# A change to a kernel

A Trainium2 kernel in raw Bass. Each change is traced through the code before it is run; then its result is given, and at the end why.

## The inputs

From the reference program:

~~~python
D_MODEL = 1024
BATCH = 1
SEQ = 512
DEPTH = 1
DEC_BATCH = 1
DEC_SEQ = 64
PAST_LEN = 256
CHUNK = 64
GLA_HEADS = 4
GLA_DK = 64
GLA_DV = 128
GLA_LOWRANK = 16
GLA_TAU = 16.0
GLA_BLOCK = 16
ATT_HEADS = 8
ATT_KV_HEADS = 2
ATT_HD = 64
IDX_HEADS = 4
IDX_DIM = 64
TOPK_MAX = 256
D_FF = 2816
EPS = 1e-6
GLA_QK = GLA_HEADS * GLA_DK
GLA_V = GLA_HEADS * GLA_DV
ATT_Q = ATT_HEADS * ATT_HD
ATT_KV = ATT_KV_HEADS * ATT_HD
MIX_WIDTH = GLA_V + ATT_Q
IN_WIDTH = 2 * GLA_QK + GLA_V + GLA_LOWRANK + GLA_V + ATT_Q + 2 * ATT_KV + IDX_HEADS * IDX_DIM + IDX_DIM + IDX_HEADS
kernel_name = 'hybrid_gla_dsa_macaron_stream_step'
_drawn_inputs = setup_inputs
def setup_inputs(seed: int = 0) -> dict:
    key = jax.random.key(seed)
    ks = iter(jax.random.split(key, 40))
    f32 = jnp.float32
    def nrm(shape, scale):
        return jax.random.normal(next(ks), shape, f32) * scale
    def gain(shape):
        return 1.0 + 0.02 * jax.random.normal(next(ks), shape, f32)
    D = D_MODEL
    return {
        'x_prompt': nrm((BATCH, SEQ, D), 1.0),
        'x_sample': nrm((DEC_BATCH, DEC_SEQ, D), 1.0),
        'c_prompt': nrm((BATCH, D), 1.0),
        'c_sample': nrm((DEC_BATCH, D), 1.0),
        'cache_k': nrm((DEPTH, DEC_BATCH, PAST_LEN, ATT_KV_HEADS, ATT_HD), 1.0),
        'cache_v': nrm((DEPTH, DEC_BATCH, PAST_LEN, ATT_KV_HEADS, ATT_HD), 1.0),
        'cache_idx_k': nrm((DEPTH, DEC_BATCH, PAST_LEN, IDX_DIM), 1.0),
        'state_gla': nrm((DEPTH, DEC_BATCH, GLA_HEADS, GLA_DK, GLA_DV), 0.5),
        'w_ada': nrm((DEPTH, D, 9 * D), 0.5 * D ** -0.5),
        'b_ada': nrm((DEPTH, 9 * D), 0.02),
        'g_ffn1': gain((DEPTH, D)),
        'w1_gate': nrm((DEPTH, D, D_FF), D ** -0.5),
        'w1_up': nrm((DEPTH, D, D_FF), D ** -0.5),
        'w1_down': nrm((DEPTH, D_FF, D), D_FF ** -0.5),
        'g_mix': gain((DEPTH, D)),
        'w_in': nrm((DEPTH, D, IN_WIDTH), D ** -0.5),
        'w_a2': nrm((DEPTH, GLA_LOWRANK, GLA_QK), GLA_LOWRANK ** -0.5),
        'b_a': nrm((DEPTH, GLA_QK), 0.1),
        'g_gla': gain((DEPTH, GLA_DV)),
        'g_q': gain((DEPTH, ATT_HD)),
        'g_k': gain((DEPTH, ATT_HD)),
        'w_out': nrm((DEPTH, MIX_WIDTH, D), MIX_WIDTH ** -0.5),
        'g_ffn2': gain((DEPTH, D)),
        'w2_gate': nrm((DEPTH, D, D_FF), D ** -0.5),
        'w2_up': nrm((DEPTH, D, D_FF), D ** -0.5),
        'w2_down': nrm((DEPTH, D_FF, D), D_FF ** -0.5),
        'g_out': gain((DEPTH, D)),
    }
def setup_inputs(seed=0):
    import zlib
    import numpy as np
    out = dict(_drawn_inputs(seed))
    spreads = {}
    factors = {'cache_k': 23.844,
     'state_gla': 3.783,
     'g_ffn1': 8.0,
     'g_gla': 179.603,
     'g_q': 200.0,
     'g_k': 25.048,
     'g_ffn2': 22.531,
     'g_out': 21.742,
     'cache_v': 8.0,
     'cache_idx_k': 6.005}
    for name, (base, spread) in spreads.items():
        noise = np.random.default_rng([zlib.crc32(name.encode()), seed]).standard_normal(out[name].shape)
        drawn = base * np.exp(spread * noise) if base else spread * noise
        out[name] = __import__('jax').numpy.asarray(drawn.astype(out[name].dtype))
    for name, factor in factors.items():
        out[name] = (out[name] * factor).astype(out[name].dtype)
    return out
~~~

## The kernel

This version passes the check below. Parts that the changes do not touch are left out, as marked.

~~~python
from contextlib import ExitStack
import numpy as np
import concourse.bass as bass
from concourse import mybir
ALU = mybir.AluOpType
ACT = mybir.ActivationFunctionType
F32 = mybir.dt.float32
F32R = mybir.dt.float32r
I32 = mybir.dt.int32
P = 128
D = 1024
KD = D // P
DFF = 2816
NF = DFF // P
NPROMPT = 512
NSAMPLE = 64
T = NPROMPT + NSAMPLE
HALF = T // 2
PAST = 256
LSAMPLE = PAST + NSAMPLE
CREDIT = 2
LAG = 4
SPARE = 2
GLA_HEADS, GLA_DK, GLA_DV, LOWRANK = 4, 64, 128, 16
CHUNK, NCHUNK = 64, T // 64
# ... lines 26 to 32 left out
TOPK_PROMPT = min(256, NPROMPT // 4)
# ... lines 34 to 38 left out
NZ = 21
# ... lines 40 to 45 left out
TILES = [(P * i, P, P * (i + 1), TOPK_PROMPT // 8) for i in range(4)] + [(NPROMPT, NSAMPLE, LSAMPLE, TOPK_SAMPLE // 8)]
# ... lines 47 to 56 left out
def program(nc, I, O):
    with ExitStack() as ctx:
        at = [-(-nc.sbuf_base // 64) * 64]
        def place(name, shape, dt=F32, offset=None):
            size = 4 * int(np.prod(shape[1:]))
            if offset is None:
                offset = at[0]
                at[0] += -(-size // 32) * 32
            return nc.alloc_sbuf_tensor_at(name, list(shape), dt, offset=offset)
        x = place("x", [P, KD, T])
# ... lines 67 to 73 stand in the diff
        sumsq = place("sumsq", [P, T])
        rstd = place("rstd", [P, T])
        tmp_a = place("tmp_a", [P, 2, T])
        tmp_b = place("tmp_b", [P, 2, T])
        cond_at = at[0]
        cond_all = place("cond_all", [P, 2, D])
        raw = place("raw", [P, 2, KD, P])
        w_hi = place("w_hi", [P, 2, KD, P], F32R)
        w_lo = place("w_lo", [P, 2, KD, P], F32R)
# ... lines 83 to 85 left out
        h_hi = place("h_hi", [P, KD, T + 2], F32R)
        h_lo = place("h_lo", [P, KD, T + 2], F32R)
        g_at = at[0]
        g_hi = place("g_hi", [P, NF, T], F32R)
        g_lo = place("g_lo", [P, NF, T], F32R)
# ... lines 91 to 138 left out
        mixed_lo = [place(f"mixed_lo{k}", [P, T], F32R, offset=where) for k, where in enumerate(
# ... lines 140 to 151 left out
        acc = ctx.enter_context(nc.psum_tensor("acc", [P, 4, 512], F32))
        aux = ctx.enter_context(nc.psum_tensor("aux", [P, 4, 512], F32))
        def sem(name):
            return ctx.enter_context(nc.semaphore(name))
        def accumulator(b):
            return acc[:, 2 * b:2 * b + 2, 0:HALF]
        def wide(b):
            return aux[:, 2 * b:2 * b + 2, 0:HALF]
        def qk_square(j):
            return (tmp_a[:, 0, :], tmp_a[:, 1, :], tmp_b[:, 0, :], tmp_b[:, 1, :], sumsq[:, :])[j]
# ... lines 162 to 168 stand in the diff
            return mixed_hi[:, k, :]
        def mix_lo(k):
            return mixed_lo[k][:, :]
        def halves(ap):
            return ap.rearrange("p (a n) -> p a n", a=2)
        small_in, x_in, mixer_in = sem("small_in"), sem("x_in"), sem("mixer_in")
        units_in = [sem(f"units_in{n}") for n in range(KD)]
        scond_zero, cond_in, cond_row_in, row_made, row_kept, last_square = (
            sem(n) for n in ("scond_zero", "cond_in", "cond_row_in", "row_made", "row_kept", "last_square"))
        raw_in = [sem(f"raw_in{n}") for n in range(2)]
        ada_in = [sem(f"ada_in{n}") for n in range(2)]
        rounded, split, used = sem("rounded"), sem("split"), sem("used")
# ... lines 181 to 183 left out
        shift_column, xs_rounded, xs_ready, late_used, late_out = (
            sem(n) for n in ("shift_column", "xs_rounded", "xs_ready", "late_used", "late_out"))
        consts_ready, sq_ready, sumsq_ready, ss_ready, rms_ready, rstd_ready, scaled, shifted, h_ready = (
            sem(n) for n in ("consts_ready", "sq_ready", "sumsq_ready", "ss_ready", "rms_ready", "rstd_ready",
                             "scaled", "shifted", "h_ready"))
        silu_ready, g_full, g_rounded, g_ready, x_part, x_added, square_made = (
            sem(n) for n in ("silu_ready", "g_full", "g_rounded", "g_ready", "x_part", "x_added", "square_made"))
# ... lines 191 to 214 left out
        FFN1, DOWN1, Z0, WOUT, FFN2, DOWN2 = np.cumsum([0, 2 * NF, 4 * KD, NZ, KD, 2 * NF]).tolist()
# ... lines 216 to 249 left out
        def _(sp):
# ... lines 251 to 253 left out
            def load_pair(p):
                for j in range(2):
                    sp.wait_ge(ada_step, p * 4 + (2 * j - 2 + SPARE))
# ... lines 257 to 283 left out
            sp.dma_start(gains[:, :, :], I["gains"]).then_inc(small_in, 16)
# ... lines 285 to 295 left out
            sp.wait_ge(used, Z0 + CREDIT)
# ... lines 297 to 328 left out
        def _(pool):
            pool.sem_inc(split, CREDIT)
# ... lines 331 to 350 left out
            def paired(first, count):
                with pool.Fori(0, count // 2) as i:
                    for s in range(2):
                        low_half(i * 2 + (first + s), (first + s) % 2)
# ... lines 355 to 360 left out
            pool.wait_ge(z_ready, NZ + SPARE)
# ... lines 362 to 369 left out
            for i in POOL_SCALED:
# ... lines 371 to 373 left out
                pool.tensor_tensor(o, o, gla_root[:, i, :].rearrange("p (h o) -> p h o", o=1).to_broadcast([P, GLA_HEADS, GLA_DV]),
                                   ALU.mult).then_inc(gla_pool_scaled, 1)
            paired(WOUT + 2, KD)
            ahead(FFN2, DOWN2, 0)
            pool.wait_ge(rstd_ready, 8)
            for n, k in enumerate(Y_POOL):
                pool.wait_ge(y_gained, n + 1)
                pool.tensor_tensor(y[:, k, :], y[:, k, :], rstd[:, :], ALU.mult).then_inc(y_pool_ready, 1)
        @block.scalar
        def _(act):
            steps = [0]
            for s in (z_ready, silu_ready):
                act.sem_inc(s, SPARE)
# ... lines 387 to 390 left out
            def round_unit(n, u, slot, nk=KD):
                act.wait_ge(raw_in[slot], n)
                act.wait_ge(used, u + 1)
                act.activation(w_hi[:, slot, 0:nk, :], raw[:, slot, 0:nk, :], ACT.Copy).then_inc(rounded, 1)
            def round_next(u, nk=KD):
                round_unit(16 * (u // 2 + 1), u, u % 2, nk)
            def rms(n):
                for half in range(2):
                    act.wait_ge(ss_ready, 2 * n + half + 1)
                    act.activation(rstd[:, HALF * half:HALF * (half + 1)], aux[:, half, 0:HALF], ACT.Sqrt, bias=eps,
                                   scale=1.0 / D).then_inc(rms_ready, 1)
            def unnormed(n, d):
                act.wait_ge(mod_ready, n)
                act.wait_ge(x_added, KD * (n - 1) + d + 1 + SPARE)
                for sample, cols in enumerate((slice(0, NPROMPT), slice(NPROMPT, T))):
                    ins = act.activation(h_hi[:, d, cols], x[:, d, cols], ACT.Copy, scale=mod[:, KD * (3 * n + 1) + d, sample:sample + 1])
                ins.then_inc(xs_rounded, 1)
            def last_squares(n):
                act.wait_ge(x_added, KD * n + SPARE)
                act.wait_ge(sumsq_ready, (KD - 1) * (n + 1) - 1 + SPARE)
# ... lines 411 to 416 stand in the diff
                    last_squares(n)
                    unnormed(n, KD - 1)
                rms(n)
# ... lines 420 to 425 stand in the diff
                            act.wait_ge(row_made, row + 1)
                            act.activation(start_row[:, row % 2, :], aux[:, 2 + row % 2, :], ACT.Copy).then_inc(row_kept, 1)
# ... lines 428 to 440 stand in the diff
                    ins.then_inc(shifted, 1)
            def ffn(n, first, down_first, next_size):
                done = NF * (n - 1)
                def silu(f):
# ... lines 445 to 466 stand in the diff
                        if s % 2 == 0:
                            silu(i * 2 + s // 2)
                for s in range(4):
                    round_next(down_first - 2 + s, KD if s < 2 else DOWN_PARTS[s % 2][1])
                    if s % 2 == 0:
                        silu(NF - 2 + s // 2)
                if n == 1:
                    for u in range(4 * KD - 2):
                        round_next(down_first + 2 + u, DOWN_PARTS[u % 2][1])
                        if u % 4 == 3:
                            unnormed(1, u // 4)
                else:
                    with act.Fori(0, KD // 2 - 1) as i:
# ... lines 480 to 482 left out
                    for q in range(6):
                        round_next(down_first + 4 * KD - 6 + q, DOWN_PARTS[q % 2][1])
                for s in range(2 if next_size else 0):
                    round_next(down_first + 4 * KD + s, next_size)
            act.wait_ge(cond_in, 16)
            act.wait_ge(scond_zero, 1)
            act.activation(scond[:, :, 0:2], cond[:, :, :], ACT.Silu).then_inc(cond_ready, 1)
            act.wait_ge(consts_ready, 2)
            for k in range(KD):
                act.wait_ge(x_in, 16)
                if k >= 2:
                    act.wait_ge(sumsq_ready, k - 1 + SPARE)
                if k < KD - 1:
                    act.activation(tmp_b[:, k % 2, :], x[:, k, :], ACT.Square).then_inc(sq_ready, 1)
                else:
                    for half in range(2):
                        cols = slice(HALF * half, HALF * (half + 1))
                        act.activation(tmp_b[:, 1, cols], x[:, k, cols], ACT.Square).then_inc(last_square, 1)
            norm(0, 0)
            act.wait_ge(cond_row_in, 16)
            act.activation(cond_all[:, :, :], cond_all[:, :, :], ACT.Silu).then_inc(cond_all_ready, 1)
            ffn(1, FFN1, DOWN1, KD)
            norm(1, 3 * KD)
            def kept_late(j):
                act.wait_ge(late_out, j + 1)
                for sample, cols in enumerate((slice(0, NPROMPT), slice(NPROMPT, T))):
                    ins = act.activation(z[:, j, cols], z[:, j, cols], ACT.Identity, bias=from_shift[:, j, sample:sample + 1])
                ins.then_inc(z_ready, 1)
            def kept_beside(j):
                act.wait_ge(used, Z0 + 2 + j + 1 + CREDIT)
                if j == 0:
                    act.activation(halves(z[HD:P, TWIN, :]), aux[0:HD, 0:2, 0:HALF], ACT.Copy)
                act.activation(halves(z[:, 2 + j, :]), wide(j), ACT.Copy).then_inc(z_ready, 1)
            def index_weights():
                act.wait_ge(iw_made, 1)
                act.activation(iw[:, 0:3, :], aux[:, 0, 0:96].rearrange("p (i n) -> p i n", i=3), ACT.Copy,
                               scale=(IDX_HEADS * HD) ** -0.5)
                act.activation(iw[0:NSAMPLE, 3, :], aux[0:NSAMPLE, 0, 96:128], ACT.Copy,
                               scale=(IDX_HEADS * HD) ** -0.5).then_inc(iw_ready, 1)
            def positive_logits(m):
# ... lines 523 to 526 left out
                act.activation(tmp_a[0:nq, m % 2, 0:nk], aux[0:nq, 1 + m % 3, 0:nk], ACT.Relu).then_inc(relu_ready, 1)
# ... lines 528 to 550 left out
            def values_by_token():
                act.wait_ge(v_turned, 1)
                act.activation(v_prompt[:, :, :], aux[:, 0, :].rearrange("p (i n) -> p i n", i=4), ACT.Copy).then_inc(v_ready, 1)
                act.activation(v_sample[0:NSAMPLE, 2, :], aux[0:NSAMPLE, 1, 0:P], ACT.Copy).then_inc(v_ready, 1)
# ... lines 555 to 558 left out
            def exponential(m):
# ... lines 560 to 565 left out
                act.activation(prob(m)[0:nq, 0:nk], prob(m)[0:nq, 0:nk], ACT.Exp, scale=-1.0,
                               bias=least[0:nq, m % 4:m % 4 + 1],
# ... lines 568 to 626 left out
            for u in range(4, NZ):
# ... lines 628 to 630 left out
                act.wait_ge(used, Z0 + u + 1 + CREDIT)
                act.activation(halves(z[:, u, :]), accumulator(u % 2),
                               ACT.Silu if GR <= u < GR + 4 else ACT.Copy).then_inc(z_ready, 1)
                between(u, 3)
            def kept_values(i):
                _, nt, _, _ = TILES[i]
                act.wait_ge(v_made, i + 1)
                act.activation(v_tok[0:nt, i, :], acc[0:nt, 0, :], ACT.Copy).then_inc(v_kept, 1)
            def kept_keys(i):
                _, nt, _, _ = TILES[i]
                act.wait_ge(k_made, i + 1)
                act.activation(k_tok[0:nt, i, :], acc[0:nt, 1, 0:2 * P], ACT.Copy).then_inc(k_kept, 1)
            def gla_out(i):
                _, nt, _, _ = TILES[i]
                act.wait_ge(inter_made, i + 1)
                act.activation(o_tok[0:nt, i, :].rearrange("p (b n) -> p b n", b=2), acc[0:nt, 0:2, 0:2 * P], ACT.Copy).then_inc(o_ready, 1)
# ... lines 647 to 659 left out
            for p in range(BESIDE_Z, PAIRS + 2):
                first, second = gla_steps(p)
                pair_begun(p)
                for s in first:
                    gla_step(s)
                pair_ended(p)
                if p == PAIRS - 1:
                    act.preload_act_table(ACT.Sqrt)
# ... lines 668 to 678 left out
            for d in range(KD):
                round_next(WOUT + 2 + d)
                if d < KD - 1:
                    unnormed(2, d)
            norm(2, 6 * KD)
            ffn(2, FFN2, DOWN2, 0)
            act.preload_act_table(ACT.Sqrt)
            rms(3)
            for k in Y_POOL:
                act.activation(y[:, k, :], x[:, k, :], ACT.Copy, scale=gains[:, 3, k:k + 1]).then_inc(y_gained, 1)
            for half in range(2):
                act.wait_ge(rstd_ready, 6 + half + 1)
                act.activation(aux[:, 2 + half, 0:HALF], rstd[:, HALF * half:HALF * (half + 1)], ACT.Copy).then_inc(rstd_kept, 1)
        @block.tensor
        def _(pe):
            pe.sem_inc(used, CREDIT)
            def product(u, slot, b, operand_hi, operand_lo, ks, first=True, last=True):
                pe.wait_ge(split, u + (1 + CREDIT))
                for n, k in enumerate(ks):
                    for m, (w, a) in enumerate(((w_hi, operand_hi), (w_hi, operand_lo), (w_lo, operand_hi))):
                        for half in range(2):
                            ins = pe.matmul(acc[:, 2 * b + half, 0:HALF], w[:, slot, n, :],
                                            a(k)[:, HALF * half:HALF * (half + 1)],
                                            start=first and n == 0 and m == 0, stop=last and n == len(ks) - 1 and m == 2)
                ins.then_inc(used, 1)
            def product_pair(u, arrived, before, hi, lo, place=acc, order=tuple(range(KD)), beside=None):
                for step in range(KD + LAG):
                    if beside and step == 3:
                        beside()
                    for b, at_k in ((0, step), (1, step - LAG)):
                        if not 0 <= at_k < KD:
                            continue
                        if at_k == 0:
                            pe.wait_ge(split, u + b + 1 + CREDIT)
                        if b == 0:
                            pe.wait_ge(arrived, before + at_k + 1)
                        k = order[at_k]
                        for m, (w, a) in enumerate(((w_hi, hi), (w_hi, lo), (w_lo, hi))):
                            for half in range(2):
                                ins = pe.matmul(place[:, 2 * b + half, 0:HALF], w[:, (u + b) % 2, k, :], a(k)[:, HALF * half:HALF * (half + 1)],
# ... lines 719 to 725 stand in the diff
                            continue
                        if k == 0:
# ... lines 728 to 744 stand in the diff
                for half in range(2):
                    pe.matmul(aux[:, half, 0:HALF], ones[:, :], sumsq[:, HALF * half:HALF * (half + 1)],
                              start=True, stop=False)
                for half in range(2):
                    pe.wait_ge(last_square, 2 * n + 1 + half)
                    pe.matmul(aux[:, half, 0:HALF], ones[:, :], tmp_b[:, 1, HALF * half:HALF * (half + 1)],
                              start=False, stop=True).then_inc(ss_ready, 1)
            def ffn(n, first, down_first):
                done = NF * (n - 1)
                def hidden(f):
                    pe.wait_ge(silu_ready, f + (done + SPARE))
                    product(f * 2 + first, first % 2, 0, tokens(h_hi), tokens(h_lo), range(KD))
                    pe.wait_ge(g_full, f + (done + SPARE))
                    product(f * 2 + (first + 1), (first + 1) % 2, 1, tokens(h_hi), tokens(h_lo), range(KD))
                pe.wait_ge(silu_ready, done + SPARE)
                pe.wait_ge(g_full, done + SPARE)
                if n == 1:
# ... lines 762 to 770 stand in the diff
                    pe.wait_ge(g_full if j else silu_ready, NF * n + SPARE)
                    for q, (k0, nk) in enumerate(DOWN_PARTS):
                        if j == 0:
                            pe.wait_ge(g_ready, NF * (n - 1) + k0 + nk + SPARE)
                        product(down_first + 4 * j + q, (down_first + q) % 2, j, tokens(g_hi), tokens(g_lo), range(k0, k0 + nk), q == 0, q == 3)
                with pe.Fori(1, KD // 2) as i:
                    for j in range(2):
                        pe.wait_ge(x_added, i * 2 + (2 * KD * (n - 1) + j - 1 + SPARE))
                        for q, (k0, nk) in enumerate(DOWN_PARTS):
                            product(i * 8 + (down_first + 4 * j + q), (down_first + q) % 2, j, tokens(g_hi), tokens(g_lo), range(k0, k0 + nk),
# ... lines 781 to 784 left out
            def start_columns(n):
                pe.wait_ge(row_kept, n + 1)
                pe.wait_ge(small_in, 48)
                pe.wait_ge(rms_ready, 2)
                if n >= 2:
                    pe.wait_ge(shift_ready, n - 1)
                for u in range(4):
                    ins = pe.matmul(aux[:, n % 2, 2 * u:2 * u + 2], start_row[:, n % 2, P * u:P * u + P], start_sum_of[:, :],
                                    start=True, stop=True)
                ins.then_inc(start_sum, 1)
            def start_rows(n):
                if n >= 2:
                    pe.wait_ge(row_kept, n - 1)
                for k in range(KD):
                    if k % (KD // 2) == 0:
                        pe.wait_ge(units_in[2 * n + k // (KD // 2)], 16)
                    group = slice(GROUP * (k % 4), GROUP * (k % 4) + GROUP)
                    ins = pe.matmul(aux[group, 2 + n % 2, :], scond[:, k, :], ada_units[:, n, k, :],
# ... lines 803 to 816 left out
            unnormed_pair(1, Z0)
            product_pair(Z0 + 2, h_ready, KD, tokens(h_hi), tokens(h_lo), aux)
            def index_weights():
                pe.wait_ge(z_ready, 4 + SPARE)
                pe.wait_ge(mixer_in, MIXER_LOADS)
                for n, (t0, nq, _, _) in enumerate(TILES[1:]):
                    ins = pe.transpose(aux[0:nq, 0, 32 * n:32 * n + 32], z[GA_ROW:GA_ROW + 32, GA, t0:t0 + nq],
# ... lines 824 to 842 left out
            def values_by_token():
                pe.wait_ge(z_ready, AV + 1 + SPARE)
# ... lines 845 to 847 left out
                pe.transpose(aux[0:NSAMPLE, 1, 0:P], z[:, AV, NPROMPT:T], ident).then_inc(v_turned, 1)
# ... lines 849 to 864 left out
            def pair_scores(p):
# ... lines 866 to 873 left out
                for kv in range(KV_HEADS):
                    rows = slice(HD * kv, HD * kv + HD)
                    keys = kT_sample[rows, :] if ti == SAMPLE else z[rows, AK, 0:nk]
                    pe.matmul(aux[0:nq, kv, 0:nk], z[rows, AQ + r, t0:t0 + nq], keys, start=True, stop=True).then_inc(s_made, 1)
# ... lines 878 to 891 left out
            def weigh(p):
# ... lines 893 to 898 left out
                last = -(-nk // P) - 1
# ... lines 900 to 950 left out
            for u in range(4, NZ):
                if u < 6:
                    pe.wait_ge(late_out, u - 3)
                else:
                    pe.wait_ge(z_ready, u - 1 + SPARE)
                pe.wait_ge(split, Z0 + u + 1 + CREDIT)
                for q in range(4):
# ... lines 958 to 963 left out
                    if q == 3:
                        ins.then_inc(used, 1)
# ... lines 966 to 995 left out
            def additions(i):
# ... lines 997 to 999 left out
                for n in chunks_of(i):
                    tokens = slice(CHUNK * (n % 2), CHUNK * (n % 2) + CHUNK)
# ... lines 1002 to 1060 left out
            def mixed(b, half, k, arrived, count):
                pe.wait_ge(split, WOUT + b + 1 + CREDIT)
# ... lines 1063 to 1077 left out
            def mixed_gla(b, half):
                for k in range(GLA_HEADS):
                    ins = mixed(b, half, k, mix_ready, 5 + GLA_HEADS * half + k)
                if half:
                    ins.then_inc(used, 1)
            pe.wait_ge(gla_in_ready, 2)
            pe.wait_ge(z_ready, NZ + SPARE)
            for p in range(BESIDE_Z, BARE):
                first, second = gla_steps(p)
# ... lines 1087 to 1094 left out
            for p in range(BARE, PAIRS):
                first, second = gla_steps(p)
# ... lines 1097 to 1128 left out
            with pe.Fori(1, KD // 2) as i:
                for j in range(2):
                    pe.wait_ge(x_added, i * 2 + (KD + j - 1 + SPARE))
                    product(i * 2 + (WOUT + j), (WOUT + j) % 2, j, mix_hi, mix_lo, range(KD))
            ffn(2, FFN2, DOWN2)
        @block.vector
        def _(vec):
            steps = [0]
            for s in (x_added, g_full, g_ready, ada_step, ada_kept, sumsq_ready):
                vec.sem_inc(s, SPARE)
# ... lines 1139 to 1144 left out
            def modulate(n, scale_at):
                wide = gains[:, n, :].rearrange("p (k o) -> p k o", o=1).to_broadcast([P, KD, 2])
                scales = mod[:, scale_at:scale_at + KD, :]
                vec.scalar_tensor_tensor(scales, scales, 1.0, wide, ALU.add, ALU.mult).then_inc(mod_ready, 1)
                vec.wait_ge(mod_ready, n)
            def half_gate(gate_at):
                gates = mod[:, gate_at:gate_at + KD, :]
                settle(vec.tensor_scalar(gates, gates, 0.5, None, ALU.mult))
            def norm_rstd(n):
                for half in range(2):
                    vec.wait_ge(rms_ready, 2 * n + half + 1)
                    part = rstd[:, HALF * half:HALF * (half + 1)]
                    vec.reciprocal(part, part).then_inc(rstd_ready, 1)
            def scaled_tile(n, k):
                vec.wait_ge(rstd_ready, 2 * n + 2)
                if k >= 3:
                    vec.wait_ge(h_ready, KD * n + k - 2)
                for s, cols in enumerate((slice(0, NPROMPT), slice(NPROMPT, T))):
                    ins = vec.scalar_tensor_tensor(scaled_x[k % 3][:, cols], x[:, k, cols], mod[:, KD * (3 * n + 1) + k, s:s + 1],
                                                   rstd[:, cols], ALU.mult, ALU.mult)
                ins.then_inc(scaled, 1)
            def low_tile(n, k, shift_at):
                vec.wait_ge(shifted, KD * n + k + 1)
                for s, cols in enumerate((slice(0, NPROMPT), slice(NPROMPT, T))):
                    ins = vec.scalar_tensor_tensor(h_lo[:, k, cols], scaled_x[k % 3][:, cols],
                                                   mod[:, shift_at + k, s:s + 1], h_hi[:, k, cols].bitcast(F32),
                                                   ALU.add, ALU.subtract)
                ins.then_inc(h_ready, 1)
            def norm(n, shift_at):
                for k in range(KD + 1):
                    if k < KD:
                        scaled_tile(n, k)
                    if k:
                        low_tile(n, k - 1, shift_at)
            def unnormed_low(n, d):
                vec.wait_ge(xs_rounded, KD * (n - 1) + d + 1)
                for sample, cols in enumerate((slice(0, NPROMPT), slice(NPROMPT, T))):
                    ins = vec.scalar_tensor_tensor(h_lo[:, d, cols], x[:, d, cols], mod[:, KD * (3 * n + 1) + d, sample:sample + 1],
                                                   h_hi[:, d, cols].bitcast(F32), ALU.mult, ALU.subtract)
                ins.then_inc(xs_ready, 1)
            def shift_columns(shift_at):
# ... lines 1186 to 1195 stand in the diff
                    vec.wait_ge(ada_in[j], p * 16 + 16)
                    for s in range(2):
                        vec.wait_ge(ada_step, p * 4 + (2 * j + s + SPARE))
                        vec.tensor_tensor_reduce(unused_products, halves(ada[:, j, :]), halves(cond_all[:, s, :]), 1.0, 0.0,
                                                 ALU.mult, ALU.add, ada_part[:, 2 * j + s:2 * j + s + 1]).then_inc(ada_step, 1)
                vec.wait_ge(ada_step, p * 4 + (4 + SPARE))
                units = mod[:, bass.ds(p * 2 + 2 * KD, 2), :].rearrange("p u s -> p (u s)")
                vec.tensor_tensor(units, units, ada_part, ALU.add).then_inc(ada_kept, 1)
            def add_out(d, b, count, made, squared, gate_at, last_chunk=False):
                vec.wait_ge(used, made)
                a = accumulator(b)
                for lo, hi, s, last in ((0, HALF, 0, 0), (HALF, NPROMPT, 0, 0), (NPROMPT, T, 1, 1)):
                    part = a[:, lo // HALF, lo % HALF:lo % HALF + hi - lo]
                    xs = x[:, bass.ds(d, 1), lo:hi].rearrange("p o n -> p (o n)")
                    gs = mod[:, bass.ds(d + gate_at, 1), s:s + 1].rearrange("p o n -> p (o n)")
                    ins = vec.scalar_tensor_tensor(xs, part, gs, xs, ALU.mult, ALU.add)
                    if last:
# ... lines 1213 to 1215 left out
                vec.wait_ge(x_added, count + (1 + SPARE))
# ... lines 1217 to 1219 left out
                if last_chunk:
                    for half in range(2):
                        xs = x[:, d, HALF * half:HALF * (half + 1)]
                        vec.tensor_tensor(tmp_b[:, b, HALF * half:HALF * (half + 1)], xs, xs, ALU.mult).then_inc(last_square, 1)
                    return
                xs = x[:, bass.ds(d, 1), :].rearrange("p o n -> p (o n)")
                vec.tensor_tensor(tmp_b[:, b, :], xs, xs, ALU.mult).then_inc(square_made, 1)
                vec.wait_ge(square_made, squared - (KD - 1) + 1)
                vec.wait_ge(sumsq_ready, squared + SPARE)
                vec.tensor_tensor(sumsq[:, :], sumsq[:, :], tmp_b[:, b, :], ALU.add).then_inc(sumsq_ready, 1)
            def zero_sumsq():
                settle(vec.memset(sumsq[:, :], 0.0))
            def ffn(n, added):
                down_first = DOWN1 if n == 1 else DOWN2
                done = NF * (n - 1)
                def hidden(f, up=accumulator(1)):
                    if n == 1:
                        pair(f)
                    vec.wait_ge(silu_ready, f + (done + 1) + SPARE)
                    vec.wait_ge(used, f * 2 + ((FFN1 if n == 1 else FFN2) + 2 + CREDIT))
# ... lines 1240 to 1256 stand in the diff
                    lo = g_lo[:, bass.ds(f, 1), :].rearrange("p o n -> p (o n)")
                    vec.tensor_copy(hi, tmp_a[:, 1, :]).then_inc(g_rounded, 1)
# ... lines 1259 to 1266 stand in the diff
                if n == 1:
                    vec.wait_ge(ada_kept, NF + SPARE)
                    modulate(1, 4 * KD)
                    shift_columns(3 * KD)
                half_gate(2 * KD if n == 1 else 8 * KD)
                zero_sumsq()
                squared = KD - 1 if n == 1 else 3 * (KD - 1)
                def added_chunk(i, j, last=False):
                    add_out(i * 2 + j, j, i * 2 + (added + j), i * 8 + (down_first + 4 * j + 4 + CREDIT),
                            i * 2 + (squared + j), 2 * KD if n == 1 else 8 * KD, last)
                for i in range(KD // 2 if n == 1 else 0):
                    for j in range(2):
                        if i < KD // 2 - 1:
                            pair(i * 2 + (NF + j))
                        added_chunk(i, j, i == KD // 2 - 1 and j == 1)
                        unnormed_low(1, 2 * i + j)
                if n == 2:
                    with vec.Fori(0, KD // 2 - 1) as i:
# ... lines 1285 to 1288 left out
            def start_mod(n):
                units = slice(2 * n, 2 * n + 2)
                scales = slice(KD + 2 * n, KD + 2 * n + 2)
                vec.wait_ge(start_sum, n + 1)
                added = mark(vec.tensor_tensor(mod[:, scales, :], mod[:, scales, :],
                                               aux[:, n % 2, 0:4].rearrange("p (u s) -> p u s", s=2), ALU.add))
                vec.tensor_tensor(mod[:, units, :], mod[:, units, :],
                                  aux[:, n % 2, 4:8].rearrange("p (u s) -> p u s", s=2), ALU.add).then_inc(shift_ready, 1)
                vec.wait_ge(vec_step, added)
                wide = gains[:, 0, units].rearrange("p (k o) -> p k o", o=1).to_broadcast([P, 2, 2])
                settle(vec.scalar_tensor_tensor(mod[:, scales, :], mod[:, scales, :], 1.0, wide, ALU.add, ALU.mult))
# ... lines 1300 to 1304 left out
            settle(vec.memset(sumsq[:, :], 0.0))
            for k in range(KD - 1):
                vec.wait_ge(sq_ready, k + 1)
                if k:
                    vec.wait_ge(sumsq_ready, k + SPARE)
                vec.tensor_tensor(sumsq[:, :], sumsq[:, :], tmp_b[:, k % 2, :], ALU.add).then_inc(sumsq_ready, 1)
# ... lines 1311 to 1317 left out
            norm(1, 3 * KD)
            for j in range(2):
                late(j, Z0 + j + 1 + CREDIT, z[:, j, :])
            vec.wait_ge(mixer_in, MIXER_LOADS)
            vec.wait_ge(z_ready, 4 + SPARE)
# ... lines 1323 to 1380 left out
            vec.wait_ge(z_ready, AQ + 4 + SPARE)
            vec.wait_ge(relu_ready, 4 * IDX_HEADS)
            tiles = [AK, AQ, AQ + 1, AQ + 2, AQ + 3]
            for j, n in enumerate(tiles):
                vec.tensor_tensor(qk_square(j), z[:, n, :], z[:, n, :], ALU.mult).then_inc(qk_sq, 1)
# ... lines 1386 to 1390 left out
            for j, n in enumerate(tiles):
                vec.wait_ge(qk_wide, j + 1)
                vec.scalar_tensor_tensor(halves(z[:, n, :]), halves(z[:, n, :]), gain_k if j == 0 else gain_sloped[:, j - 1:j],
                                         wide(j % 2), ALU.mult, ALU.mult).then_inc(qk_ready, 1)
            vec.wait_ge(qk_ready, 5)
            vec.tensor_copy(kT_sample[:, PAST:LSAMPLE], z[:, AK, NPROMPT:T]).then_inc(keys_joined, 1)
            def gla_inputs(part):
                q, k, scale = z[:, GQ:GQ + 2, :], z[:, GK:GK + 2, :], GLA_DK ** -0.5
                if part == 0:
                    vec.wait_ge(exp_ready, 5)
                    vec.wait_ge(z_ready, GV + SPARE)
# ... lines 1402 to 1408 left out
                else:
                    vec.wait_ge(vec_step, steps[0])
                    vec.scalar_tensor_tensor(q, q, scale, exp_q[:, :, :], ALU.mult, ALU.mult).then_inc(gla_in_ready, 1)
                    vec.tensor_tensor(k, k, exp_end[:, :, :], ALU.mult).then_inc(gla_in_ready, 1)
# ... lines 1413 to 1459 left out
            def gla_inverse():
# ... lines 1461 to 1465 left out
                for i in range(len(TILES)):
                    if i in VECTOR_SCALED:
# ... lines 1468 to 1470 left out
                        vec.tensor_tensor(o, o, root, ALU.mult).then_inc(gla_scaled, 1)
            def gla_finish(i):
                t0, nt, _, _ = TILES[i]
                vec.wait_ge(gla_turned, i + 1)
                vec.scalar_tensor_tensor(z[:, GV:GV + 4, t0:t0 + nt], aux[:, OUT_BANK[i], :].rearrange("p (h n) -> p h n", h=4)[:, :, 0:nt],
                                         gain_gla, z[:, GR:GR + 4, t0:t0 + nt], ALU.mult, ALU.mult).then_inc(gla_done, 1)
# ... lines 1477 to 1495 left out
            def attended(g):
# ... lines 1497 to 1499 left out
                vec.tensor_tensor(z[:, AQ:AQ + 4, t0:t0 + nq], aux[:, 2, :].rearrange("p (r q) -> p r q", r=4)[:, :, 0:nq],
                                  inverse_t[:, :, 0:nq], ALU.mult).then_inc(att_ready, 1)
# ... lines 1502 to 1523 left out
            for p in range(BESIDE_Z, PAIRS + 1):
                first, second = gla_steps(p)
# ... lines 1526 to 1530 left out
                for s in first:
# ... lines 1532 to 1557 left out
                    gla_finish(3)
                    gla_finish(SAMPLE)
            modulate(2, 7 * KD)
            shift_columns(6 * KD)
            zero_sumsq()
            def mixed_chunk(i, j, last=False):
                add_out(i * 2 + j, j, i * 2 + (KD + j), i * 2 + (WOUT + j + 1 + CREDIT), i * 2 + (2 * (KD - 1) + j),
                        5 * KD, last)
            for i in range(KD // 2):
                for j in range(2):
# ... lines 1568 to 1574 stand in the diff
            vec.wait_ge(rstd_kept, 2)
            for k in Y_VECTOR:
                vec.scalar_tensor_tensor(halves(y[:, k, :]), halves(x[:, k, :]), gains[:, 3, k:k + 1], wide(1),
                                         ALU.mult, ALU.mult).then_inc(y_ready, 1)
def constants():
    p = np.arange(P)
    out = np.zeros((P, NCONST), np.float32)
    def put(name, value, rows=P):
        a, w = CONST_AT[name]
        out[0:rows, a:a + w] = np.asarray(value, np.float32).reshape(rows, w)
# ... lines 1585 to 1597 left out
INPUTS = {
    "x": (P, KD, T), "cond": (P, KD, 2), "cond_row": (1, 2 * D), "b_ada": (P, 9 * KD, 2), "gains": (P, 4, KD), "small": (P, 6), "const": (P, NCONST),
    "w_ada_units": (KD // 2, P, KD, 4 * P), "w_ada_rows": (7 * KD, P, D), "w_in": (NZ, P, D), "w_a2": (LOWRANK, 2 * P),
    "w_out": (KD, P, D), "w1_gate": (NF, P, D), "w1_up": (NF, P, D), "w1_down": (KD, P, DFF),
    "w2_gate": (NF, P, D), "w2_up": (NF, P, D), "w2_down": (KD, P, DFF),
    "cache_kT": (P, PAST), "cache_ikT": (P, PAST), "cache_v": (P, 2, P), "state": (P, 2, GLA_DV),
}
OUTPUTS = {"yT": (P, KD, T), "kT": (P, T), "vT": (P, T), "ikT": (HD, T), "state_prompt": (P, 2, GLA_DV),
           "state_sample": (P, 2, GLA_DV)}
def laid_out(v):
# ... lines 1608 to 1620 left out
    out["gains"] = np.stack([by_partition(v[n][0]) for n in ("g_ffn1", "g_mix", "g_ffn2", "g_out")], axis=1)
# ... lines 1622 to 1645 left out
def kernel(**inputs):
# ... lines 1647 to 1650 left out
    made = {n: nc.dram_tensor(f"{n}_out", shape, F32, kind="ExternalOutput").ap() for n, shape in OUTPUTS.items()}
# ... lines 1652 to 1656 left out
    first, second = (r[n].transpose(1, 0, 2).reshape(1, 1, GLA_HEADS, GLA_DK, GLA_DV)
# ... lines 1658 to 1661 left out
~~~

## The check

Each version is built for the chip and then run in the instruction-level simulator with its race detector on. The run must end, and the outputs must be finite and agree with the reference within bounds. A version can fail by a data race, a semaphore race, a deadlock, NaN or inf, wrong values, a read of memory that it has not written, or a refusal by the build. The simulator fills memory that was never written with NaN and refuses most reads of bytes that still belong to an earlier tile. The race detector takes semaphore waits and drains, with what follows from them, as order. Queue order serves between TensorE's matmuls and transposes, except in the row-tile case below; on another engine it does not order a compute instruction's write after an earlier compute instruction's read, whatever the distance. It also counts as data races, when nothing orders them, two engines on one PSUM bank and 32-partition quadrant, reads included; two matmuls from different row tiles of one tiling mode into one bank and quadrant; and two Pool instructions in which different Q7 cores both read or both write the same 16 partitions, the cores being counted from each operand's start partition. A wait on an engine's compute instruction covers its earlier compute instructions. Most reads of SBUF or PSUM bytes last written under another tensor's name are refused, padding included.

## Change 1, to the kernel above

~~~diff
--- before.py
+++ after.py
@@ -67,7 +67,7 @@
         mod = place("mod", [P, 9 * KD, 2])
         gains = place("gains", [P, 4, KD])
         scalars = place("scalars", [P, 8])
-        from_shift = gains[:, 0, 0:4].rearrange("p (j s) -> p j s", j=2)
+        from_shift = gains[:, 0, :].rearrange("p (j s) -> p j s", j=4)
         eps, ada_part = scalars[:, 0:1], scalars[:, 4:8]
         ones = place("ones", [P, P])
         row_at = at[0]
@@ -162,7 +162,7 @@
         def prob(m):
             return (tmp_a, tmp_a, tmp_b, tmp_b)[m % 4][:, m % 2, :]
         unused_products = aux[:, 2:4, :]
-        scaled_x = tmp_a[:, 0, :], tmp_a[:, 1, :], sumsq[:, :]
+        scaled_x = tmp_b[:, 0, :], tmp_b[:, 1, :], sumsq[:, :]
         def tokens(a):
             return lambda k: a[:, k, 0:T]
         def mix_hi(k):
@@ -411,6 +411,12 @@
                 for half in range(2):
                     cols = slice(HALF * half, HALF * (half + 1))
                     act.activation(tmp_b[:, 1, cols], x[:, KD - 1, cols], ACT.Square).then_inc(last_square, 1)
+            def silu_late(f):
+                act.wait_ge(late_out, 2 * f + 3)
+                for sample, cols in enumerate((slice(0, NPROMPT), slice(NPROMPT, T))):
+                    ins = act.activation(tmp_a[:, 0, cols], tmp_a[:, 0, cols], ACT.Silu,
+                                         bias=from_shift[:, 2 * f, sample:sample + 1])
+                ins.then_inc(silu_ready, 1)
             def norm(n, shift_at):
                 act.preload_act_table(ACT.Sqrt)
                 if n:
@@ -420,6 +426,10 @@
                 first = Z0 if n == 1 else FFN2
                 if n:
                     round_next(first + 2)
+                if n == 2:
+                    act.preload_act_table(ACT.Silu)
+                    silu_late(0)
+                    round_next(first + 3)
                 for k in range(KD):
                     if n == 0:
                         for row in {0: (0, 1), 2: (2,), 6: (3,)}.get(k, ()):
@@ -428,13 +438,15 @@
                         if k < 2:
                             round_next(k)
                         act.wait_ge(shift_ready, k // 2 + 1)
-                    if n and k == 2:
+                    if n == 1 and k == 2:
                         round_next(first + 3)
+                    if n == 2 and k in (2, 4):
+                        round_next(first + 4 + (k - 2) // 2)
                     act.wait_ge(scaled, KD * n + k + 1)
                     if n and k < KD - 1:
                         act.wait_ge(late_used, (KD - 1) * (n - 1) + k + 1)
                     elif n:
-                        act.wait_ge(used, first + 2 + CREDIT)
+                        act.wait_ge(used, first + 2 * n + CREDIT)
                     for s, cols in enumerate((slice(0, NPROMPT), slice(NPROMPT, T))):
                         ins = act.activation(h_hi[:, k, cols], scaled_x[k % 3][:, cols], ACT.Identity,
                                              bias=mod[:, shift_at + k, s:s + 1])
@@ -445,22 +457,10 @@
                     act.wait_ge(used, f * 2 + (first + 1 + CREDIT))
                     act.wait_ge(g_full, f + (done + SPARE))
                     act.activation(halves(tmp_a[:, 0, :]), accumulator(0), ACT.Silu).then_inc(silu_ready, 1)
-                def silu_late():
-                    act.wait_ge(late_out, 3)
-                    for sample, cols in enumerate((slice(0, NPROMPT), slice(NPROMPT, T))):
-                        ins = act.activation(tmp_a[:, 0, cols], tmp_a[:, 0, cols], ACT.Silu,
-                                             bias=from_shift[:, 0, sample:sample + 1])
-                    ins.then_inc(silu_ready, 1)
-                def silu_beside():
-                    act.wait_ge(used, first + 3 + CREDIT)
-                    act.wait_ge(g_full, 1 + (done + SPARE))
-                    act.activation(halves(tmp_a[:, 0, :]), wide(0), ACT.Silu).then_inc(silu_ready, 1)
-                act.preload_act_table(ACT.Silu)
                 if n == 2:
-                    silu_late()
-                    round_next(first + 4)
-                    silu_beside()
-                    round_next(first + 5)
+                    silu_late(1)
+                else:
+                    act.preload_act_table(ACT.Silu)
                 with act.Fori(0 if n == 1 else 1, NF // 2 - 1) as i:
                     for s in range(4):
                         round_unit(i * 32 + 16 * ((first + s) // 2 + 2), i * 4 + (first + 2 + s), (first + s) % 2)
@@ -719,7 +719,7 @@
                                                 start=at_k == 0 and m == 0, stop=at_k == KD - 1 and m == 2)
                         if at_k == KD - 1:
                             ins.then_inc(used, 1)
-            def unnormed_pair(n, u):
+            def unnormed_pair(n, u, place=acc, last=True):
                 for step in range(KD + LAG):
                     for b, k in ((0, step), (1, step - LAG)):
                         if not 0 <= k < KD:
@@ -728,17 +728,19 @@
                             pe.wait_ge(split, u + b + 1 + CREDIT)
                             pe.wait_ge(x_added, KD * n - 1 + b + SPARE)
                             pe.wait_ge(shift_column, n)
+                            if place is aux:
+                                pe.wait_ge(rms_ready, 2 * n + 2)
                         if b == 0:
                             pe.wait_ge(xs_ready, KD * (n - 1) + k + 1)
                         for m, (w, a) in enumerate(((w_hi, h_hi), (w_hi, h_lo), (w_lo, h_hi))):
                             for half, cols in enumerate((slice(0, HALF), slice(HALF, T + 2))):
-                                ins = pe.matmul(acc[:, 2 * b + half, 0:HALF + 2 * half], w[:, (u + b) % 2, k, :], a[:, k, cols],
+                                ins = pe.matmul(place[:, 2 * b + half, 0:HALF + 2 * half], w[:, (u + b) % 2, k, :], a[:, k, cols],
                                                 start=k == 0 and m == 0, stop=k == KD - 1 and m == 2)
                         if k == KD - 1:
                             ins.then_inc(used, 1)
-                        elif b == 1:
+                        elif b == 1 and last:
                             ins.then_inc(late_used, 1)
-                    if step == LAG - 1:
+                    if step == LAG - 1 and place is acc:
                         mean_square(n)
             def mean_square(n):
                 pe.wait_ge(sumsq_ready, (KD - 1) * (n + 1) + SPARE)
@@ -762,9 +764,12 @@
                     product_pair(first, h_ready, 0, tokens(h_hi), tokens(h_lo), beside=last_row)
                     hidden(1)
                 else:
-                    unnormed_pair(2, first)
-                    product_pair(first + 2, h_ready, 2 * KD, tokens(h_hi), tokens(h_lo), aux)
-                with pe.Fori(1, NF // 2) as i:
+                    unnormed_pair(2, first, last=False)
+                    unnormed_pair(2, first + 2, aux)
+                    pe.wait_ge(late_out, 4)
+                    product_pair(first + 4, h_ready, 2 * KD, tokens(h_hi), tokens(h_lo))
+                    hidden(3)
+                with pe.Fori(n, NF // 2) as i:
                     for s in range(2):
                         hidden(i * 2 + s)
                 for j in range(2):
@@ -1186,10 +1191,10 @@
                 shifts = mod[:, shift_at:shift_at + KD, :]
                 settle(vec.tensor_copy(h_hi[:, :, T:T + 2], shifts))
                 vec.tensor_tensor(h_lo[:, :, T:T + 2], shifts, h_hi[:, :, T:T + 2].bitcast(F32), ALU.subtract).then_inc(shift_column, 1)
-            def late(j, made, out):
+            def late(j, made, out, place=acc, column=None):
                 vec.wait_ge(used, made)
-                vec.tensor_tensor(halves(out), accumulator(j), halves(rstd[:, :]), ALU.mult)
-                vec.tensor_copy(from_shift[:, j, :], acc[:, 2 * j + 1, HALF:HALF + 2]).then_inc(late_out, 1)
+                vec.tensor_tensor(halves(out), place[:, 2 * j:2 * j + 2, 0:HALF], halves(rstd[:, :]), ALU.mult)
+                vec.tensor_copy(from_shift[:, j if column is None else column, :], place[:, 2 * j + 1, HALF:HALF + 2]).then_inc(late_out, 1)
             def pair(p):
                 vec.wait_ge(ada_kept, p + SPARE)
                 for j in range(2):
@@ -1240,17 +1245,18 @@
                     vec.wait_ge(g_ready, f + done + SPARE)
                     vec.tensor_tensor(halves(tmp_a[:, 1, :]), halves(tmp_a[:, 0, :]), up, ALU.mult).then_inc(g_full, 1)
                     rounded_hidden(f)
-                def hidden_late():
-                    vec.wait_ge(h_ready, 3 * KD)
-                    late(0, FFN2 + 1 + CREDIT, tmp_a[:, 0, :])
-                    late(1, FFN2 + 2 + CREDIT, tmp_a[:, 1, :])
-                    vec.wait_ge(late_out, 4)
-                    vec.wait_ge(silu_ready, done + 1 + SPARE)
+                def hidden_late(f, place):
+                    vec.wait_ge(rstd_ready, 6)
+                    vec.wait_ge(g_ready, done + f + SPARE)
+                    late(0, FFN2 + 2 * f + 1 + CREDIT, tmp_a[:, 0, :], place, 2 * f)
+                    late(1, FFN2 + 2 * f + 2 + CREDIT, tmp_a[:, 1, :], place, 2 * f + 1)
+                    vec.wait_ge(late_out, 2 * f + 4)
+                    vec.wait_ge(silu_ready, done + f + 1 + SPARE)
                     for sample, cols in enumerate((slice(0, NPROMPT), slice(NPROMPT, T))):
-                        ins = vec.scalar_tensor_tensor(tmp_a[:, 1, cols], tmp_a[:, 1, cols], from_shift[:, 1, sample:sample + 1],
+                        ins = vec.scalar_tensor_tensor(tmp_a[:, 1, cols], tmp_a[:, 1, cols], from_shift[:, 2 * f + 1, sample:sample + 1],
                                                        tmp_a[:, 0, cols], ALU.add, ALU.mult)
                     ins.then_inc(g_full, 1)
-                    rounded_hidden(0)
+                    rounded_hidden(f)
                 def rounded_hidden(f):
                     vec.wait_ge(g_full, f + (done + 1) + SPARE)
                     hi = g_hi[:, bass.ds(f, 1), :].rearrange("p o n -> p (o n)")
@@ -1259,8 +1265,9 @@
                     vec.wait_ge(g_rounded, f + (done + 1))
                     vec.tensor_tensor(lo, tmp_a[:, 1, :], hi.bitcast(F32), ALU.subtract).then_inc(g_ready, 1)
                 if n == 2:
-                    hidden_late()
-                    hidden(1, wide(1))
+                    hidden_late(0, acc)
+                    norm(2, 6 * KD)
+                    hidden_late(1, aux)
                 with vec.Fori(n - 1, NF // 2) as i:
                     for s in range(2):
                         hidden(i * 2 + s)
@@ -1568,7 +1575,6 @@
                     mixed_chunk(i, j, i == KD // 2 - 1 and j == 1)
                     unnormed_low(2, 2 * i + j)
             norm_rstd(2)
-            norm(2, 6 * KD)
             vec.wait_ge(stored, 16 * 5)
             ffn(2, 2 * KD)
             norm_rstd(3)
~~~

### Trace

1. Hunks, in order.
- `from_shift`: now all 8 columns of `gains[:, 0, :]`, shape [P,4,2] (was 4 columns).
- `scaled_x`: slots 0 and 1 move from `tmp_a` to `tmp_b`; slot 2 stays `sumsq`.
- act: `silu_late(f)` added, waits `late_out` 2f+3.
- act `norm(2)`: Silu preload, `silu_late(0)` and `round_next(first + 3)` before the k loop; `round_next` of first+4 and first+5 at k=2,4; last wait `used >= first + 2*n + CREDIT`.
- act `ffn(2)`: `silu_beside` and two roundings removed; `silu_late(1)` kept.
- PE `unnormed_pair(n, u, place, last)`: may target `aux`; `late_used` only if `last`; `mean_square` only for `acc`.
- PE `ffn(2)`: two unnormed pairs, wait `late_out` 4, product pair in `acc`, `hidden(3)`, Fori from 2.
- vec `late` gets `place`, `column`; `hidden_late(f, place)` is used for f=0 in `acc` and f=1 in `aux`, with `norm(2, 6 * KD)` moved between them.

2. `from_shift`. The rearrange of 8 columns into (4,2) is legal, and each bias is a [P,1] slice. Are the g_ffn1 gains still needed? `start_mod` reads `gains[:, 0, units]` and settles; `modulate(1)`, `modulate(2)` and y read rows 1, 2 and 3. The z phase still writes columns 0 and 1, and `kept_late` reads those. FFN2 writes pairs 0,1 and then 2,3. Each pair is written by `late` before `silu_late` or the product reads it. This closes.

3. `scaled_x` in `tmp_b`. Can `scaled_tile` overwrite squares still being read? The final square in `tmp_b[:, 1]` is read by the PE in `mean_square`, whose last matmul increments `ss_ready`. Act's `rms` waits on that, vec waits `rms_ready`, and `scaled_tile` waits `rstd_ready` 2n+2. `tmp_b[:, 0]` was last read by vec's add of chunk 6, which increments `sumsq_ready`; the PE waits (KD-1)(n+1)+SPARE before `mean_square`. Both half-buffers are therefore free through the same chain, for n=0, 1 and 2.

4. What follows each norm in `tmp_b`? After norm 0, `add_out` writes it. Vec's reads in `low_tile` precede `h_ready`, the PE waits that, and `add_out` waits `used`. After norm 1, `qk_square` waits `z_ready`, which descends from PE products that waited `h_ready`. Act's reads precede `shifted`, which vec awaited. Left-out z-phase users of `tmp_b` are not visible; any that waits on the z units or on `late_out` is covered too. After norm 2, `hidden_late(1)` and `hidden` use only `tmp_a`, so `tmp_b` rests until `add_out`.

5. PE first pair, u=FFN2, `acc`. `mean_square(2)` runs at step 3, and the units raise `used` to FFN2+1+CREDIT and FFN2+2+CREDIT. `late_used` stays at 7, left by n=1. Does the second pair collide with `rms(2)` in aux banks 0 and 1? It waits `rms_ready` 2*2+2=6, and act supplies 5 and 6 with the reads of both halves. Banks 2 and 3: earlier act reads precede that same increment, and earlier vec reads precede the `x_added` and `xs_ready` increments awaited. The TensorE writes share one queue. Column widths are 288 and 290 fp32, within one bank. This closes.

6. Weights of the second pair. act `round_next(first+2)` needs `used >= FFN2+3`, that is CREDIT plus completion of unit FFN2. `round_next(first+3)` needs FFN2+4, completion of unit FFN2+1. Between them `silu_late(0)` waits `late_out` 3, set by vec `late(0)`, which waits only `rstd_ready` 6, `g_ready` 24 (22 FFN1 tiles + SPARE) and `used` FFN2+3. None of these needs act's next instruction. Pool's splits follow `rounded`. There is no cycle.

7. Overwriting h. The unnormed h must survive both pairs. `h_hi[k]` for k<7 waits `late_used >= 7+k+1`, raised only by the second pair's b=1 matmul at k, which follows every first-pair matmul and b=0 at k. For k=7, `used >= FFN2+4+CREDIT`, both pairs complete. For n=1 the expression is Z0+2+CREDIT, as before. `h_lo` is rewritten after `shifted`, so it inherits the order. Shift columns T:T+2 are not touched by the norm.

8. Could the k loop block? At k=0, `scaled` 17 comes from vec after `hidden_late(0)`, which needs `silu_ready` 22+1+2; act has already issued that Silu. At k=2, `round_next(first+4)` needs `used >= FFN2+5`, completion of unit FFN2+2; the PE reaches it without any norm result. At k=4, first+5 needs unit FFN2+3, likewise. Vec's `h_ready` throttle at k>=3 waits for its own `low_tile`, which awaits `shifted`; act resumes. This closes.

9. The acc reuse: `pe.wait_ge(late_out, 4)` follows vec's reads of all four acc banks (both `late` calls of f=0, with increments on each closing copy). Then `product_pair(first+4, h_ready, 16, ...)` writes `acc` while vec's f=1 reads `aux`; the banks are different.

10. f=1 on vec. `late(0, FFN2+3+CREDIT, ..., aux, 2)` and `late(1, FFN2+4+CREDIT, ..., aux, 3)`: `used` matches the second pair. Rewriting `tmp_a`: `g_ready` 22+1+2 follows f=0's last read, and `silu_ready` was awaited before f=0's multiply. act waits `late_out` 5 and increments `silu_ready`; vec waits `late_out` 6 and `silu_ready` 26 (22+1+1+2). Then `g_full`, `g_rounded` and `g_ready` advance once per f. Counts agree.

11. The g buffers may overlay mixer storage, and f=0 now writes `g_hi[:, 0]` before norm 2. Earlier the wait was `h_ready` 3*KD. Do old readers finish? WOUT products on the PE precede `used` FFN2+1. vec waits `stored` 80 before `ffn(2)`. act's earlier reads precede its `silu_ready` increment, and Pool's splits precede the awaited PE units. The printed lines order these.

12. Steady loops. act Fori begins at i=1 with unit first+6 and `silu(2)`, needing `used` for unit first+4 and `g_full` 2+22+2; both are supplied. raw_in: 32+16*(first//2+2) equals 16*((first+6)//2+1). Vec `hidden(2)` reads `accumulator(1)` after `used` FFN2+6+CREDIT, unit first+5. The PE's `hidden(3)` uses units first+6 and first+7 behind `silu_ready` and `g_full` 3+22+2, that is f=2 consumed. Fori 2..10 covers hidden 4..21; the last trip ends at units first+42 and first+43. act rounds the last units outside its loop as before. Nothing is skipped or repeated.

13. Tables and arithmetic. Silu is preloaded before `silu_late(0)`; the k loop then uses Identity and Copy. The Trainium skill (ScalarE activation LUTs) puts cheap functions such as copy and identity in every set as filler, so `silu_late(1)` still finds Silu. f=1 computes W(x·scale)·rstd plus the shift product, algebraically the normed product, exactly as f=0. Values hold.

14. Weighing. No fault appears. The riskiest new access is the second unnormed pair writing aux banks 0 and 1 right after the rms reads, closed by `pe.wait_ge(rms_ready, 2 * n + 2)`; next is the h overwrite, closed by `late_used` coming only from the second pair. Unseen users of `tmp_b` leave a small residue. Forecast: the version passes.

Verdict before the run: it passes the check (chance of passing: 87 in 100).

### Result

The version passed the check. It also gave the right result on a Trainium2 chip.

## Why change 1 passed

A near version failed with a data race:

~~~text
RaceCondition: Single-core race (core 0)
READ(rstd_55) without proper synchronization with prior op WRITE(rstd_55) which is DVE instruction #888, but this READ is only synchronized with DVE instructions through #887.
Prior Instruction I-7616 : DVE Reciprocal wait:S[rms_ready]>=5 out=[dt.float32@rstd_55_set:[[576, 128], [1, 288]]] in=[dt.float32@rstd_55_set:[[576, 128], [1, 288]]]  update:S[rstd_ready]++1
Current Instruction I-7622 : DVE TensorTensor wait:S[used]>=108 out=[dt.float32@tmp_a_56_set:[[1152, 128], [1, 576]]] in=[dt.float32@acc_set:[[2048, 128], [512, 2], [1, 288]], dt.float32@rstd_55_set:[[576, 128], [1, 576]]] op=AluOpType.mult 
~~~

From that version to this one:

~~~diff
--- before.py
+++ after.py
@@ -1247,4 +1247,5 @@
                     rounded_hidden(f)
                 def hidden_late(f, place):
+                    vec.wait_ge(rstd_ready, 6)
                     vec.wait_ge(g_ready, done + f + SPARE)
                     late(0, FFN2 + 2 * f + 1 + CREDIT, tmp_a[:, 0, :], place, 2 * f)
~~~

The change moves `norm(2, 6 * KD)` behind `hidden_late(0, acc)`. Before it, `hidden_late` waited `h_ready` 3*KD, which came after `scaled_tile` had waited `rstd_ready` 2*2+2. The first `late` now multiplies by `rstd` soon after `norm_rstd(2)` wrote it, on the same engine. `vec.wait_ge(rstd_ready, 6)` supplies the order: the two halves raise `rstd_ready` to 5 and 6.

The near version lacks only that line. Its message names the pair: the Reciprocal behind `rms_ready` >= 5 (the first half, 288 columns) and the TensorTensor behind `used` >= 108, which reads all 576 columns of `rstd`. FFN2 is 105, so 108 is FFN2+1+CREDIT, the f=0 call. The READ was synchronized only through DVE #887, the write being #888. The `g_ready` and `used` waits do not order that write.

The deciding rule comes from the check's race detector, which takes waits and drains as order. The Trainium skill (VectorE) agrees that the DRAIN alone does not make a same-engine read-after-write safe, though in its measurements one intervening op removed the stale read. The near version on a chip: not run.

The other new risks hold too: `rms_ready` 6 guards the aux banks, and `late_used`, with `used` for k=7, guards the h overwrite.

The trace in hindsight. The forecast was right. Steps 5 to 10 carried it, closing aux banks 0 and 1, the h overwrite, the `tmp_a` hand-offs and the counts. The `rstd` read was never tested as a risk: step 6 lists `rstd_ready` 6 only in a deadlock argument, and step 14 ranks aux first.

Step 11 is false in "WOUT products on the PE precede `used` FFN2+1". The last WOUT unit brings `used` to FFN2+CREDIT = 107; FFN2+1 is 106, one unit short. The wait actually made is FFN2+1+CREDIT = 108, so the order holds.

Step 2 leans on `settle`, whose body is left out; steps 4, 5 and 11 lean on left-out users of `tmp_b`, aux and the g storage. The pass settles those doubts for the simulator.

To carry over. When a block is moved later on an engine, list the semaphore waits inside it that also ordered the code now ahead of it, here `rstd_ready` inside `scaled_tile`. Under this check, a VectorE read of a value that the same engine just wrote needs a semaphore wait or a drain between the two.
